# A change to a kernel

A Trainium2 kernel in raw Bass. Each change is traced through the code before it is run; then its result is given, and at the end why.

## The inputs

From the reference program:

~~~python
D_MODEL = 1024
BATCH = 1
SEQ = 256
DEPTH = 2
N_A_LAYERS = DEPTH // 2
N_B_LAYERS = DEPTH - N_A_LAYERS
A_HEADS = 4
A_QK_DIM = D_MODEL // 2 // A_HEADS
A_V_DIM = D_MODEL // A_HEADS
A_CHUNK = 64
GATE_SOFTCAP = 15.0
A_IN_DIM = 2 * A_HEADS * A_QK_DIM + 2 * A_HEADS * A_V_DIM + 2 * A_HEADS
B_GROUPS = ((128, 1), (512, 4), (2048, 16))
N_GROUPS = len(B_GROUPS)
B_HEAD_DIM = 64
B_HEADS = D_MODEL // B_HEAD_DIM
B_BLOCK = 128
REL_BUCKETS = 32
REL_MAX_DIST = 2048
D_FF = 2816
CONV_WIDTH = 3
EPS = 1e-6
kernel_name = "yoco_mlstm_dilated_attn_convffn"
_drawn_inputs = setup_inputs
def setup_inputs(seed: int = 0) -> dict:
    key = jax.random.key(seed)
    ks = jax.random.split(key, 20)
    f32 = jnp.float32
    nrm = lambda k, s, sc: jax.random.normal(k, s, f32) * sc
    att_w = N_GROUPS * B_HEADS * B_HEAD_DIM
    return {
        "x": nrm(ks[0], (BATCH, SEQ, D_MODEL), 1.0),
        "a_norm_g": 1.0 + nrm(ks[1], (N_A_LAYERS, D_MODEL), 0.02),
        "a_w_in": nrm(ks[2], (N_A_LAYERS, D_MODEL, A_IN_DIM), D_MODEL ** -0.5),
        "a_b_if": jnp.concatenate([nrm(ks[3], (N_A_LAYERS, A_HEADS), 0.1),
                                   3.0 + 3.0 * jax.random.uniform(ks[4], (N_A_LAYERS, A_HEADS), f32)], axis=-1),
        "a_hnorm_g": 1.0 + nrm(ks[5], (N_A_LAYERS, A_HEADS, A_V_DIM), 0.02),
        "a_w_out": nrm(ks[6], (N_A_LAYERS, A_HEADS * A_V_DIM, D_MODEL), (A_HEADS * A_V_DIM) ** -0.5),
        "kv_norm_g": 1.0 + nrm(ks[7], (D_MODEL,), 0.02),
        "w_kv": nrm(ks[8], (D_MODEL, 2 * att_w), D_MODEL ** -0.5),
        "b_norm_g": 1.0 + nrm(ks[9], (N_B_LAYERS, D_MODEL), 0.02),
        "b_w_q": nrm(ks[10], (N_B_LAYERS, D_MODEL, att_w), D_MODEL ** -0.5),
        "b_w_out": nrm(ks[11], (N_B_LAYERS, B_HEADS * B_HEAD_DIM, D_MODEL), (B_HEADS * B_HEAD_DIM) ** -0.5),
        "rel_bias": nrm(ks[12], (REL_BUCKETS, N_GROUPS * B_HEADS), 0.5),
        "f_norm_g": 1.0 + nrm(ks[13], (DEPTH, D_MODEL), 0.02),
        "f_w_up": nrm(ks[14], (DEPTH, D_MODEL, 2 * D_FF), D_MODEL ** -0.5),
        "f_conv_w": nrm(ks[15], (DEPTH, CONV_WIDTH, 2 * D_FF), CONV_WIDTH ** -0.5),
        "f_conv_b": nrm(ks[16], (DEPTH, 2 * D_FF), 0.01),
        "f_w_down": nrm(ks[17], (DEPTH, D_FF, D_MODEL), D_FF ** -0.5),
        "final_norm_g": 1.0 + nrm(ks[18], (D_MODEL,), 0.02),
    }
def setup_inputs(seed=0):
    import zlib
    import numpy as np
    out = dict(_drawn_inputs(seed))
    spreads = {}
    factors = {'a_hnorm_g': 4.619,
     'kv_norm_g': 8.0,
     'b_norm_g': 8.0,
     'f_norm_g': 2.861,
     'f_conv_b': 5.929,
     'final_norm_g': 2.901}
    for name, (base, spread) in spreads.items():
        noise = np.random.default_rng([zlib.crc32(name.encode()), seed]).standard_normal(out[name].shape)
        drawn = base * np.exp(spread * noise) if base else spread * noise
        out[name] = __import__('jax').numpy.asarray(drawn.astype(out[name].dtype))
    for name, factor in factors.items():
        out[name] = (out[name] * factor).astype(out[name].dtype)
    return out
~~~

## The kernel

This version passes the check below. Parts that the changes do not touch are left out, as marked.

~~~python
from contextlib import ExitStack
import concourse.bass as bass
import numpy as np
from concourse import mybir
P = 128
D = 1024
S = 256
KD = D // P
NT = S // P
CW = 256
SLOT = KD * CW
RING = 3
AH, DK, DV = 4, 128, 256
# ... lines 14 to 16 left out
NG, BH, DH = 3, 16, 64
HB = CW // DH
NHB = BH // HB
EPS = 1e-6
CAP = 15.0
BUCKETS, MAXD = 32, 2048
GROUPS = ((128, 1), (512, 4), (2048, 16))
DIST = 384
# ... lines 25 to 28 left out
U_QKV, U_BOUT = 50, 86
# ... lines 30 to 33 left out
T_QKV, T_BOUT = 42, 78
T_UP1, T_DOWN1 = 82, 104
E_UP0, E_QKV, E_UP1, E_END = 24, 68, 140, 184
# ... lines 37 to 40 left out
BODY = (("q", 1), ("k", 1), ("q", 2), ("k", 2), ("v", 0), ("v", 1), ("v", 2), ("q", 0), ("k", 0))
U_BODY = 52
# ... lines 43 to 58 left out
def build(nc, xT, vectors, b_if, a_w_in, a_w_out, w_kv, b_w_q, b_w_out, rel_bias, f_w_up,
          f_w_down, onehot, mask, group, out):
    ctx = ExitStack()
    with ctx:
        sems = {}
        def sem(name):
            sems[name] = ctx.enter_context(nc.semaphore(name))
            return sems[name]
        at = [(int(nc.sbuf_base) + 63) // 64 * 64]
        def place(name, shape, dt=F32, arena=None):
            cur = at if arena is None else arena
            n = 4
            for s in shape[1:]:
                n *= s
            t = nc.alloc_sbuf_tensor_at(name, shape, dt, offset=cur[0])
            cur[0] += (n + 63) // 64 * 64
            return t
        raw = [place(f"raw{s}", [P, SLOT]) for s in range(RING)]
        whi = [place(f"whi{s}", [P, KD, CW], F32R) for s in range(RING)]
        wlo = [place(f"wlo{s}", [P, KD, CW], F32R) for s in range(RING)]
        X = place("X", [P, KD, S])
# ... lines 80 to 102 stand in the diff
        hsq = place("hsq", [P, AH, 2, S], F32, ar)
        wg = place("wg", [P, KD, 2 * AH], F32, ar)
        wgh = place("wgh", [P, KD, 2 * AH], F32R, ar)
        wgl = place("wgl", [P, KD, 2 * AH], F32R, ar)
        gtm = place("gtm", [P, NT, 2 * AH], F32, ar)
        qT = place("qT", [P, AH, S], F32, ar)
        kT = place("kT", [P, AH, S], F32, ar)
        Vm = place("Vm", [P, NT, AH * DV], F32, ar)
# ... lines 111 to 115 left out
        gn = place("gn", [AH, S], F32, ar)
        gc = place("gc", [AH, S], F32, ar)
        gm = place("gm", [AH, S], F32, ar)
# ... lines 119 to 124 stand in the diff
        EB = place("EB", [P, AH, S], F32, ar)
        den = place("den", [P, AH, S], F32, ar)
        dinv = place("dinv", [P, AH, S], F32, ar)
        assert ar[0] <= nc.sbuf_usable_end, ar[0]
        hroot = place("hroot", [P, AH, S], F32, [base + 2 * 8192 + 4 * 256])
        hrs = place("hrs", [P, AH, S], F32, [base + 2 * 8192 + 4 * 256 + 4096])
        ar = [base]
        hs = place("hs", [P, KF, 2, S], F32R, ar)
        ub = place("ub", [P, 4, S + 2], F32, ar)
        cb = place("cb", [P, 4, S], F32, ar)
        gb = place("gb", [P, 2, S], F32, ar)
        hb_ = place("hb", [P, 2, S], F32, ar)
# ... lines 137 to 147 stand in the diff
        lsum = place("lsum", [P, 2 * HB], F32, ar)
        linv = place("linv", [P, 2 * HB], F32, ar)
        carry = place("carry", [P, 2], F32, ar)
        assert ar[0] <= nc.sbuf_usable_end, ar[0]
        ar = [base]
        Y = place("Y", [P, KD, S], F32, ar)
        assert at[0] <= nc.sbuf_usable_end
        bank = [ctx.enter_context(nc.psum_tensor(f"bank{b}", [P, 512], F32)) for b in range(3)]
        two = [ctx.enter_context(nc.psum_tensor(f"banks{b}", [P, 1024], F32)) for b in (34, 56)]
        bank += [two[0][:, 0:512], two[0][:, 512:1024], two[1][:, 0:512], two[1][:, 512:1024]]
        bank.append(ctx.enter_context(nc.psum_tensor("bank7", [P, 512], F32)))
        bvd = nc.dram_tensor("bias_by_distance", (NG * BH, DIST), F32, kind="Internal")
        raw_in = [sem(f"raw_in{s}") for s in range(RING)]
        hi_done = [sem(f"hi_done{s}") for s in range(RING)]
        lo_done = [sem(f"lo_done{s}") for s in range(RING)]
        w_used = [sem(f"w_used{s}") for s in range(RING)]
        x_in = [sem("x_in0"), sem("x_in1")]
        v_in, c_in, g_in = sem("v_in"), sem("c_in"), sem("g_in")
        bv_out, bi_in, y_out = sem("bv_out"), [sem(f"bi_in{h}") for h in range(HB)], sem("y_out")
        consts = sem("consts")
        bt_done, bt_copied = sem("bt_done"), sem("bt_copied")
        tile_done = sem("tile_done")
# ... lines 170 to 178 left out
        root_done, rstd_done = sem("root_done"), sem("rstd_done")
# ... lines 180 to 192 left out
        mhi_done, mlo_done = sem("mhi_done"), sem("mlo_done")
        pad_done = sem("pad_done")
        t1_done, cA_done, cB_done = sem("t1_done"), sem("cA_done"), sem("cB_done")
# ... lines 196 to 204 stand in the diff
            return n // RING + i * (step // RING) if step else n // RING
        def ge(eng, s, v):
            if not (isinstance(v, int) and v <= 0):
# ... lines 208 to 213 stand in the diff
        def _(sp):
            def load(n, i, step, src, nk):
                s = n % RING
                if n >= RING:
                    sp.wait_ge(lo_done[s], rnd(n, i, step))
                sp.dma_start(raw[s][:, 0:nk * CW].rearrange("p (k c) -> p k c", c=CW),
                             src).then_inc(raw_in[s], 16)
            def cols(w, c):
                return w.rearrange("(k p) n -> p k n", p=P)[:, :, bass.ds(c, CW)]
            w_in = a_w_in[0]
            for u in range(12):
                load(U_IN + u, 0, 0, cols(w_in, u * CW), KD)
                if u == 0:
                    for half in range(2):
                        ks = slice(4 * half, 4 * half + 4)
                        sp.dma_start(X[:, ks, :], xT[:, ks, :]).then_inc(x_in[half], 16)
            for u in range(4):
                load(U_AOUT + u, 0, 0, cols(a_w_out[0], u * CW), KD)
# ... lines 232 to 246 left out
            def block_unit(n, i, step, hb, kind, g):
                w = b_w_q[0] if kind == "q" else w_kv
                load(n, i, step, cols(w, hb * CW + (g + NG * (kind == "v")) * D), KD)
            block_unit(U_QKV, 0, 0, 0, "q", 0)
            block_unit(U_QKV + 1, 0, 0, 0, "k", 0)
            with sp.Fori(0, NHB - 1) as i:
                for j, (kind, g) in enumerate(BODY):
                    block_unit(U_BODY + j, i, 9, i + 1 if j >= 7 else i, kind, g)
            for j, (kind, g) in enumerate(BODY[:7]):
                block_unit(U_BODY + 27 + j, 0, 0, NHB - 1, kind, g)
            for u in range(4):
                load(U_BOUT + u, 0, 0, cols(b_w_out[0], u * CW), KD)
# ... lines 259 to 263 left out
            sp.wait_ge(y_out, 16 * 4)
            sp.wait_ge(bv_out, 16)
        @block.gpsimd
# ... lines 267 to 283 stand in the diff
                s = n % RING
                pool.wait_ge(hi_done[s], rnd(n, i, step) + 1)
                g.tensor_tensor(wlo[s][:, :, :], raw[s][:, :].rearrange("p (k c) -> p k c", c=CW),
                                whi[s][:, :, :].bitcast(F32), ALU.subtract).then_inc(lo_done[s], 1)
            for n in range(U_IN, 6):
                if n % RING:
                    lo(n)
            pool.wait_ge(dm_exp, 2 * AH)
            g.affine_select(out=EE[:, :, 0:S], in_=EE[:, :, 0:S], compare_op=ALU.is_ge, fill=0.0,
                            base=0, pattern=[[0, AH], [1, S]], channel_multiplier=-1)\
                .then_inc(dm_done, 1)
            g.affine_select(out=EE[:, :, S:384], in_=EE[:, :, S:384], compare_op=ALU.is_ge,
                            fill=0.0, base=0, pattern=[[0, AH], [1, P]], channel_multiplier=-1)\
                .then_inc(dm_done, 1)
            with pool.Fori(0, (U_END - 7) // RING) as i:
                for n in (7, 8):
                    lo(n, i, RING)
        @block.scalar
        def _(act):
            a = nc.scalar
            def hi(n, i=0, step=0):
                s = n % RING
                act.wait_ge(raw_in[s], (rnd(n, i, step) + 1) * 16)
                if n >= RING:
                    act.wait_ge(w_used[s], rnd(n, i, step))
                a.activation(whi[s][:, :, :], raw[s][:, :].rearrange("p (k c) -> p k c", c=CW),
                             ACT.Copy).then_inc(hi_done[s], 1)
            def post(k, q, sets, i=0, dq=0):
# ... lines 312 to 317 left out
                for dst, gain in sets:
                    a.activation(dst[:, bass.ds(k, 1), 0, :], X[:, bass.ds(k, 1), :], ACT.Copy,
                                 scale=vcols[:, bass.ds(k + gain, 1)]).then_inc(xhi_done, 1)
                a.activation(sq[:, q % 2, :], X[:, bass.ds(k, 1), :].rearrange("p a t -> p (a t)"),
                             ACT.Square).then_inc(sq_done, 1)
            def warm_root():
                a.activation(wroot[:, :], epsc[:, :], ACT.Sqrt).then_inc(warm, 1)
            def root_of(s, width, b):
# ... lines 326 to 332 stand in the diff
                a.activation(sig[:, k, :], sig[:, k, :], ACT.Sigmoid).then_inc(sig_done, 1)
            def m_hi(k):
                act.wait_ge(hg_done, k + 1)
                a.activation(xsB[:, k, 0, :], hm[:, k // 2, k % 2, :], ACT.Copy)\
                    .then_inc(mhi_done, 1)
            act.dma_start(vcols[:, :], vectors).then_inc(v_in, 16)
            act.dma_start(wg[:, :, :], a_w_in[0].rearrange("(k p) n -> p k n", p=P)
                          [:, :, 12 * CW:12 * CW + 2 * AH]).then_inc(g_in, 16)
            act.dma_start(bif[:, :], b_if).then_inc(g_in, 16)
            act.dma_start(oh[:], onehot).then_inc(c_in, 16)
# ... lines 343 to 349 stand in the diff
            for k in range(KD):
                post(k, k, ((xsA, V_A),))
            hi(1)
            root_of(0, S + NT, 7)
            hi(2)
            act.wait_ge(g_in, 32)
            a.activation(wgh[:, :, :], wg[:, :, :], ACT.Copy).then_inc(wgh_done, 1)
            for u in range(12):
                if u == 3:
                    act.wait_ge(gseq, 2)
                    a.activation(gt[:, :, :], gz[:, :, :], ACT.Tanh, scale=1.0 / CAP).then_inc(gact, 1)
                    act.wait_ge(gact, 1)
                    a.activation(gp[:, :], gt[:, 1, :], ACT.Exp, scale=-CAP).then_inc(gact, 1)
                    act.wait_ge(gact, 2)
                    a.activation(gl[:, :], gp[:, :], ACT.Ln, bias=onec[0:AH, 0:1])\
                        .then_inc(gact, 1)
                    act.wait_ge(bt_copied, 1)
                    act.dma_start(bvd.ap(), bv[:, :]).then_inc(bv_out, 16)
                    act.wait_ge(gseq, 6)
                    a.activation(gx[:, :], gd[:, :], ACT.Exp).then_inc(gates_done, 1)
                if u == 5:
                    for b in range(2):
                        act.wait_ge(eb_done, b + 1)
                        a.activation(EB[:, 2 * b:2 * b + 2, :],
                                     bank[(3, 7)[b]][:, :].rearrange("p (h t) -> p h t", h=2),
                                     ACT.Copy).then_inc(eb_copied, 1)
# ... lines 376 to 381 left out
                for h in {7: (0, 1), 8: (2,), 9: (3,)}.get(u, ()):
                    act.wait_ge(den_done, h + 1)
                    a.activation(den[:, h, :], bank[7][:, 0:S], ACT.Abs).then_inc(den_abs, 1)
# ... lines 385 to 410 left out
            def ffn(layer, u_up, e_up, u_down, q0, sets, s):
                f0, p0 = 4 * PAIRS * layer, PAIRS * layer
                def first_tap(p, g):
                    for c in range(2):
# ... lines 415 to 418 left out
                        a.activation(cb[:, j, :], ub[:, j, 2:S + 2], ACT.Identity,
                                     scale=conv_col(layer, 2, ch), bias=conv_col(layer, 3, ch))\
# ... lines 421 to 443 left out
                with act.Fori(0, 3) as i:
                    hi(u_down + 3, i, 3)
                    hi(u_down + 4, i, 3)
                    for c in range(2):
                        post(i * 2 + c, q0 + c, sets, i, 2)
                    hi(u_down + 5, i, 3)
                for n in (12, 13):
                    if u_down + n < U_END:
                        hi(u_down + n)
# ... lines 453 to 455 left out
                if u_down + 14 < U_END:
                    hi(u_down + 14)
            ffn(0, U_UP0, E_UP0, U_DOWN0, 16, ((xsA, V_KV), (xsB, V_B)), 1)
# ... lines 459 to 469 stand in the diff
                    act.wait_ge(nmx_done, hb * 8 + (s + 1))
# ... lines 471 to 498 stand in the diff
            for u in range(4):
                if u == 3:
                    warm_root()
# ... lines 502 to 504 left out
                hi(U_BOUT + u + 3)
            ffn(1, U_UP1, E_UP1, U_DOWN1, 32, (), 3)
            root_of(4, S, 6)
        @block.vector
        def _(dve):
            v = nc.vector
            def lo(n, i=0, step=0):
                if n % RING or n >= U_END:
                    return
                dve.wait_ge(hi_done[0], rnd(n, i, step) + 1)
                v.tensor_tensor(wlo[0][:, :, :], raw[0][:, :].rearrange("p (k c) -> p k c", c=CW),
                                whi[0][:, :, :].bitcast(F32), ALU.subtract).then_inc(lo_done[0], 1)
# ... lines 517 to 521 left out
            def post(k, q, x0, sets, i=0, dq=0):
                for m, (dst, gain) in enumerate(sets):
                    dve.wait_ge(xhi_done, x0 + m + 1 + i * (dq * len(sets)))
                    v.scalar_tensor_tensor(dst[:, bass.ds(k, 1), 1, :], X[:, bass.ds(k, 1), :],
                                           vcols[:, bass.ds(k + gain, 1)],
                                           dst[:, bass.ds(k, 1), 0, :].bitcast(F32),
                                           ALU.mult, ALU.subtract).then_inc(xlo_done, 1)
# ... lines 529 to 532 left out
            def gated(k):
# ... lines 534 to 536 left out
                v.scalar_tensor_tensor(hk, hk, col(V_HN + k), sig[:, k, :], ALU.mult, ALU.mult)\
                    .then_inc(hg_done, 1)
            def m_lo(k):
                dve.wait_ge(mhi_done, k + 1)
                v.tensor_tensor(xsB[:, k, 1, :], hm[:, k // 2, k % 2, :],
# ... lines 542 to 548 stand in the diff
                    dve.wait_ge(w_used[n % RING], rnd(n, i, step) + 1)
                else:
                    dve.wait_ge(tile_done, m + 1)
            def residual(k, c, m, n, b, i=0, step=0):
                complete(c, m, n, i, step)
                xk = X[:, bass.ds(k, 1), :].rearrange("p a t -> p (a t)")
                v.tensor_tensor(xk, xk, bank[b][:, 0:S], ALU.add).then_inc(x_new, 1)
# ... lines 556 to 561 left out
            rstd_of(0, S + NT)
            dve.wait_ge(wgh_done, 1)
            v.tensor_tensor(wgl[:, :, :], wg[:, :, :], wgh[:, :, :].bitcast(F32), ALU.subtract)\
                .then_inc(wgl_done, 1)
            for u in range(12):
# ... lines 567 to 573 left out
                if u == 3:
                    dve.wait_ge(bt_done, 1)
                    v.tensor_copy(bv[:, :], bank[6][0:NG * BH, 0:DIST]).then_inc(bt_copied, 1)
# ... lines 577 to 590 left out
                    v.tensor_tensor(gd[:, :], gn[:, :], gm[:, :], ALU.subtract).then_inc(gseq, 1)
                if u == 5:
                    dve.wait_ge(ct_done, 1)
                    v.tensor_copy(cS[:, :, :].rearrange("p s h -> p (s h)"),
                                  bank[4][:, 0:NT * AH]).then_inc(cs_done, 1)
                    dve.wait_ge(cs_done, 1)
                    for h in range(AH):
                        dve.wait_ge(mb_done, 2 * (h // 2) + 2)
                        m = bank[5 + h // 2][:, (h % 2) * S:(h % 2 + 1) * S]
                        v.tensor_scalar(EE[:, h, 0:S], m, cS[:, 0, h:h + 1], 0.0,
                                        ALU.subtract, ALU.max).then_inc(ee_done, 1)
                        v.tensor_scalar(EE[:, h, S:384], m[:, P:S], cS[:, 1, h:h + 1], 0.0,
                                        ALU.subtract, ALU.max).then_inc(ee_done, 1)
# ... lines 604 to 610 left out
                for h in {7: (0, 1), 8: (2,), 9: (3,)}.get(u, ()):
# ... lines 612 to 615 left out
                    v.reciprocal(dinv[:, h, :], den[:, h, :]).then_inc(dinv_done, 1)
# ... lines 617 to 635 left out
                for c in range(2):
                    t = 2 * u + c
                    complete(c, T_IN + u, U_IN + u)
                    ps = bank[t % 3][:, 0:S]
# ... lines 640 to 654 left out
            def outproj(u0, t0, q0, x0, sets):
                acc_clear(q0)
                for u in range(4):
                    lo(u0 + u + 2)
                    for c in range(2):
                        residual(2 * u + c, c, t0 + u, u0 + u, c)
                    for c in range(2):
                        dve.wait_ge(x_new, q0 + 2 * u + c + 1 - KD)
                        post(2 * u + c, q0 + 2 * u + c, x0 + 2 * u + c, sets)
            outproj(U_AOUT, T_AOUT, 8, 8, ((xsA, V_F0),))
            def ffn(layer, u_up, t_up, u_down, t_down, q0, x0, sets, s):
# ... lines 666 to 673 left out
                def taps(p, g):
                    for c in range(2):
                        j = 2 * g + c
                        dve.wait_ge(t1_done, 4 * p + (f0 + j + 1))
                        v.scalar_tensor_tensor(cb[:, j, :], ub[:, j, 1:S + 1],
                                               conv_col(layer, 1, p * 2 + (KF * g + c)),
                                               cb[:, j, :], ALU.mult, ALU.add).then_inc(cA_done, 1)
                    for c in range(2):
                        j = 2 * g + c
                        dve.wait_ge(cA_done, 4 * p + (f0 + j + 1))
                        v.scalar_tensor_tensor(cb[:, j, :], ub[:, j, 0:S],
                                               conv_col(layer, 0, p * 2 + (KF * g + c)),
                                               cb[:, j, :], ALU.mult, ALU.add).then_inc(cB_done, 1)
# ... lines 687 to 720 left out
                def column(i, n, ii, step, last):
# ... lines 722 to 724 left out
                    m = 6 if last else 0
                    for c in range(2):
                        residual(i * 2 + c, c, i + t_down, n + 2, 4 + c, ii, step)
                    for c in range(2):
                        dve.wait_ge(x_new, q0 + m + c + 1 - KD + ii * (0 if last else 2))
                        post(i * 2 + c, q0 + m + c, x0 + (m + c) * len(sets), sets, ii,
                             0 if last else 2)
# ... lines 732 to 737 stand in the diff
                hb = NHB - 1 if last else i
                def evac(j, c):
                    read_qkv(n0 + j, i, step, hb * 9 + (2 + j), 2 + j, c, *BODY[j])
                def biased(s):
                    h, tt = divmod(s, 2)
                    w = P * (1 + tt)
                    dve.wait_ge(sc_done, hb * 8 + (s + 1))
                    if tt == 0:
                        dve.wait_ge(bi_in[h], hb * 16 + 16)
# ... lines 747 to 753 stand in the diff
                        scale=1.0, scalar=-3e38, op0=ALU.add, op1=ALU.max,
                        accum_out=mxx[:, s:s + 1]).then_inc(smax_done, 1)
# ... lines 756 to 783 stand in the diff
                    evac(j, 0)
                    evac(j, 1)
                biased(0)
# ... lines 787 to 814 stand in the diff
                if kind == "q":
                    o = v.scalar_tensor_tensor(
                        QT[:, g, c, :].rearrange("p (a t) -> p a t", a=NT)[:, :, ::-1],
                        ps.rearrange("p (a t) -> p a t", a=NT), DH ** -0.5,
                        rstd[:, 0:S].rearrange("p (a t) -> p a t", a=NT), ALU.mult, ALU.mult)
# ... lines 820 to 826 stand in the diff
            for u in range(2):
                if u:
                    lo(U_QKV + u + 2)
# ... lines 830 to 834 left out
            outproj(U_BOUT, T_BOUT, 24, 32, ((xsB, V_F1),))
            ffn(1, U_UP1, T_UP1, U_DOWN1, T_DOWN1, 32, 40, (), 3)
            rstd_of(4, S)
            for k in range(KD):
                v.scalar_tensor_tensor(Y[:, k, :], X[:, k, :], col(V_FIN + k), rstd[:, 0:S],
                                       ALU.mult, ALU.mult).then_inc(yn_done, 1)
        @block.tensor
        def _(pe):
            t_ = nc.tensor
            def three(ps, hi_w, lo_w, hi_x, lo_x, first, last):
                t_.matmul(ps, hi_w, hi_x, start=first, stop=False)
                t_.matmul(ps, hi_w, lo_x, start=False, stop=False)
                return t_.matmul(ps, lo_w, hi_x, start=False, stop=last)
            def unit(n, xs, banks, i=0, step=0, ks=(0, KD), ktot=KD, wait_bank=(), k_wait=None,
                     token_major=False):
                s = n % RING
                pe.wait_ge(lo_done[s], rnd(n, i, step) + 1)
# ... lines 852 to 854 left out
                for k, c in order:
# ... lines 856 to 859 left out
                    cs = slice(c * P, (c + 1) * P)
                    first, last = k == 0, k == ktot - 1
                    kk = k - k0
                    if token_major:
                        ps = bank[banks[c]][:, 0:CW]
                        t_.matmul(ps, xs[:, k, 0, cs], whi[s][:, kk, :], start=first, stop=False)
                        t_.matmul(ps, xs[:, k, 0, cs], wlo[s][:, kk, :], start=False, stop=False)
                        mm = t_.matmul(ps, xs[:, k, 1, cs], whi[s][:, kk, :], start=False,
                                       stop=last)
                    else:
                        mm = three(bank[banks[c]][:, 0:S], whi[s][:, kk, cs], wlo[s][:, kk, cs],
                                   xs[:, k, 0, :], xs[:, k, 1, :], first, last)
                    if (k, c) == order[-1]:
                        mm.then_inc(w_used[s], 1)
                    elif last:
                        mm.then_inc(tile_done, 1)
            def sums(s, b, tokens):
                pe.wait_ge(acc_done, 8 * (s + 1))
                mm = t_.matmul(bank[b][:, 0:S], ones[:], acc[:, :], start=True, stop=True)
                if tokens:
                    for tt in range(NT):
# ... lines 881 to 887 stand in the diff
                unit(U_IN + u, xsA, [t % 3, (t + 1) % 3], wait_bank=waits,
                     k_wait=(lambda k: pe.wait_ge(xlo_done, k + 1)) if u == 0 else None,
                     token_major=4 <= u < 8)
                if u == 0:
                    sums(0, 7, True)
                if u == 1:
                    pe.wait_ge(wgl_done, 1)
                    for tt in range(NT):
                        ps = bank[3][:, tt * 2 * AH:(tt + 1) * 2 * AH]
                        ts_ = slice(tt * P, (tt + 1) * P)
                        for k in range(KD):
                            t_.matmul(ps, xsA[:, k, 0, ts_], wgh[:, k, :], start=k == 0, stop=False)
                            t_.matmul(ps, xsA[:, k, 0, ts_], wgl[:, k, :], start=False, stop=False)
                            mm = t_.matmul(ps, xsA[:, k, 1, ts_], wgh[:, k, :], start=False,
                                           stop=k == KD - 1)
                    mm.then_inc(gates_ps, 1)
                if u == 2:
                    pe.wait_ge(c_in, 64)
                    t_.matmul(bank[6][0:NG * BH, 0:DIST], rb[:, :], oh[:, :], start=True,
                              stop=False)
                    t_.matmul(bank[6][0:NG * BH, 0:DIST], gs[:, :], mk[:, :], start=False,
                              stop=True).then_inc(bt_done, 1)
                    pe.wait_ge(gtm_done, 2)
                    for j in range(2):
                        for tt in range(NT):
                            mm = t_.transpose(bank[4][0:AH, j * S + tt * P:j * S + (tt + 1) * P],
                                              gtm[:, tt, j * AH:(j + 1) * AH], ident[:])
                    mm.then_inc(gtt_done, 1)
                if u == 4:
                    pe.wait_ge(gates_done, 1)
                    for st in range(NT):
                        mm = t_.transpose(bank[4][:, st * AH:(st + 1) * AH],
                                          gc[:, st * P:(st + 1) * P], ident[0:AH, 0:AH])
                    mm.then_inc(ct_done, 1)
# ... lines 922 to 924 left out
                    for h in range(AH):
                        mm = t_.matmul(bank[(3, 7)[h // 2]][:, (h % 2) * S:(h % 2 + 1) * S],
                                       sel[:, h, :], gx[:, :], start=True, stop=True)
                        if h % 2:
                            mm.then_inc(eb_done, 1)
# ... lines 930 to 938 left out
                for h in {6: (0, 1), 7: (2,), 8: (3,)}.get(u, ()):
# ... lines 940 to 946 left out
                    for c in range(2):
                        cs = slice(h * DV + c * P, h * DV + (c + 1) * P)
                        t_.matmul(b[:, c * S:(c + 1) * S], Vm[:, 0, cs], SD[:, h, 0:S],
                                  start=True, stop=False)
                        mm = t_.matmul(b[:, c * S + P:(c + 1) * S], Vm[:, 1, cs],
                                       SD[:, h, S:384], start=False, stop=True)
                    mm.then_inc(num_done, 1)
                if u in (7, 9):
                    for h in (0, 1) if u == 7 else (2, 3):
                        pe.wait_ge(hsq_done, h + 1)
                        ps = bank[3 + h // 2][:, (h % 2) * S:(h % 2 + 1) * S]
                        t_.matmul(ps, ones[:], hsq[:, h, 0, :], start=True, stop=False)
                        mm = t_.matmul(ps, ones[:], hsq[:, h, 1, :], start=False, stop=True)
                        if h % 2:
                            mm.then_inc(hss_done, 1)
            def outproj(u0, e0, xs, k_wait, q0):
                pe.wait_ge(ev_done, e0)
                for u in range(4):
                    unit(u0 + u, xs, [0, 1],
                         wait_bank=[(x_new, q0 - KD + 2 * u + c - 1) for c in range(2)] if u else (),
                         k_wait=None if u else k_wait)
# ... lines 968 to 990 left out
            outproj(U_AOUT, E_UP0, xsB, lambda k: pe.wait_ge(mlo_done, k + 1), 8)
            ffn(U_UP0, E_UP0, U_DOWN0, 0, xsA, 8, 16, 1)
            def tile_of(n, i, step, ev, u, c, kind, k_wait=None):
                s = n % RING
                if c == 0:
                    pe.wait_ge(lo_done[s], rnd(n, i, step) + 1)
                pe.wait_ge(ev_done, ev + (c - 2))
                ps = bank[(2 * u + c) % 3][:, 0:CW]
                cs = slice(c * P, (c + 1) * P)
                xs = xsB if kind == "q" else xsA
                for k in range(KD):
                    if k_wait and c == 0:
                        k_wait(k)
                    first, last = k == 0, k == KD - 1
                    if kind == "v":
                        t_.matmul(ps, xs[:, k, 0, cs], whi[s][:, k, :], start=first, stop=False)
                        t_.matmul(ps, xs[:, k, 0, cs], wlo[s][:, k, :], start=False, stop=False)
                        mm = t_.matmul(ps, xs[:, k, 1, cs], whi[s][:, k, :], start=False, stop=last)
                    else:
                        mm = three(ps, whi[s][:, k, cs], wlo[s][:, k, cs], xs[:, k, 0, :],
                                   xs[:, k, 1, :], first, last)
                mm.then_inc(w_used[s] if c else tile_done, 1)
            def block(i, step, last):
                n0 = U_BODY + (27 if last else 0)
                hb = NHB - 1 if last else i
                def tile(j, c):
                    tile_of(n0 + j, i, step, hb * 18 + (E_QKV + 2 * (2 + j)), 2 + j, c, BODY[j][0])
                def scores(s):
                    h, tt = divmod(s, 2)
                    rows = slice((h % 2) * DH, (h % 2 + 1) * DH)
                    w = P * (1 + tt)
                    if s == 0:
                        pe.wait_ge(ev_done, hb * 18 + (E_QKV + 12))
                    else:
                        pe.wait_ge(smax_done, hb * 8 + s)
                    for g in range(NG):
                        mm = t_.matmul(two[0][:, g * w:(g + 1) * w],
                                       QT[rows, g, h // 2, tt * P:(tt + 1) * P],
                                       KT[rows, g, h // 2, 0:w], start=True, stop=True)
# ... lines 1030 to 1066 stand in the diff
                scores(0)
                for m in range(6):
                    tile(4 + m // 2, m % 2)
                    scores(m + 1)
                    turned(m)
                if not last:
# ... lines 1073 to 1075 left out
                if not last:
                    tile(7, 1)
                mixed(0)
                mixed(1)
                turned(7)
                if not last:
# ... lines 1082 to 1091 stand in the diff
                            (lambda k: pe.wait_ge(xlo_done, 16 + 2 * k + 2)) if u == 0 else None)
                if u == 0:
                    sums(2, 7, True)
# ... lines 1095 to 1101 stand in the diff
    def cols(a):
        return np.asarray(a).reshape(-1, P).T
    g = {n: np.asarray(a) for n, a in inputs.items()}
    vectors = [g["a_norm_g"], g["kv_norm_g"], g["b_norm_g"], g["f_norm_g"][0], g["f_norm_g"][1],
# ... lines 1106 to 1128 left out
~~~

## The check

Each version is built for the chip and then run in the instruction-level simulator with its race detector on. The run must end, and the outputs must be finite and agree with the reference within bounds. A version can fail by a data race, a semaphore race, a deadlock, NaN or inf, wrong values, a read of memory that it has not written, or a refusal by the build. The simulator fills memory that was never written with NaN and refuses most reads of bytes that still belong to an earlier tile.

## Change 1, to the kernel above

~~~diff
--- before.py
+++ after.py
@@ -80,23 +80,15 @@
         xsA = place("xsA", [P, KD, 2, S], F32R)
         xsB = place("xsB", [P, KD, 2, S], F32R)
         ident = place("ident", [P, P])
-        anti = place("anti", [P, P])
         ones = place("ones", [P, P])
-        sel = place("sel", [AH, AH, P])
         vcols = place("vcols", [P, V_END])
         acc = place("acc", [P, S])
         sq = place("sq", [P, 2, S])
-        root = place("root", [P, S + NT])
         rstd = place("rstd", [P, S + NT])
         bif = place("bif", [AH, 2])
         epsc = place("epsc", [P, 1])
         onec = place("onec", [P, 1])
         wroot = place("wroot", [P, 1])
-        bv = place("bv", [NG * BH, DIST])
-        oh = place("oh", [BUCKETS, DIST])
-        mk = place("mk", [NG, DIST])
-        gs = place("gs", [NG, NG * BH])
-        rb = place("rb", [BUCKETS, NG * BH])
         base = at[0]
         ar = [base]
         hm = place("hm", [P, AH, 2, S], F32, ar)
@@ -119,6 +111,12 @@
         gd = place("gd", [AH, S], F32, ar)
         gx = place("gx", [AH, S], F32, ar)
         gones = place("gones", [AH, S], F32, ar)
+        sel = place("sel", [AH, AH, P], F32, ar)
+        bv = place("bv", [NG * BH, DIST], F32, ar)
+        oh = place("oh", [BUCKETS, DIST], F32, ar)
+        mk = place("mk", [NG, DIST], F32, ar)
+        gs = place("gs", [NG, NG * BH], F32, ar)
+        rb = place("rb", [BUCKETS, NG * BH], F32, ar)
         cS = place("cS", [P, NT, AH], F32, ar)
         EE = place("EE", [P, AH, 384], F32, ar)
         SD = place("SD", [P, AH, 384], F32, ar)
@@ -137,11 +135,12 @@
         ar = [base]
         QT = place("QT", [P, NG, 2, S], F32, ar)
         KT = place("KT", [P, NG, 2, S], F32, ar)
-        Va = place("Va", [P, NT, NG, CW], F32, ar)
-        PT = place("PT", [P, HB, 9, P], F32, ar)
-        Bi = place("Bi", [P, HB, NG, S], F32, ar)
+        Vh = place("Vh", [P, NT, NG, CW], F32R, ar)
+        Vl = place("Vl", [P, NT, NG, CW], F32R, ar)
+        PTh = place("PTh", [P, HB, NG, 3, P], F32R, ar)
+        PTl = place("PTl", [P, HB, NG, 3, P], F32R, ar)
+        Bi = place("Bi", [P, 2, NG, S], F32, ar)
         SB = place("SB", [P, 2, NG * S], F32, ar)
-        ohb = place("ohb", [P, NT, CW], F32, ar)
         aTs = place("aTs", [P, KD, 2, S], F32R, ar)
         nmx = place("nmx", [P, 2 * HB], F32, ar)
         mxx = place("mxx", [P, 2 * HB], F32, ar)
@@ -196,9 +195,10 @@
         silu_done, mul_done = sem("silu_done"), sem("mul_done")
         hhi_done, hlo_done = sem("hhi_done"), sem("hlo_done")
         sc_done, smax_done, nmx_done = sem("sc_done"), sem("smax_done"), sem("nmx_done")
-        exp_done, tr_done, pt_done = sem("exp_done"), sem("tr_done"), sem("pt_done")
-        pv_done, linv_done, o_done = sem("pv_done"), sem("linv_done"), sem("o_done")
-        flip_done, ahi_done, alo_done = sem("flip_done"), sem("ahi_done"), sem("alo_done")
+        exp_done, linv_done, p_done = sem("exp_done"), sem("linv_done"), sem("p_done")
+        tr_done, pthi_done, ptlo_done = sem("tr_done"), sem("pthi_done"), sem("ptlo_done")
+        vhi_done, pv_done = sem("vhi_done"), sem("pv_done")
+        ahi_done, alo_done = sem("ahi_done"), sem("alo_done")
         yn_done = sem("yn_done")
         block = ctx.enter_context(nc.Block())
         def rnd(n, i=0, step=0):
@@ -208,6 +208,16 @@
                 eng.wait_ge(s, v)
         def col(c):
             return vcols[:, c:c + 1]
+        def head_out(hb, h, part):
+            rows = slice((h % 2) * DH, (h % 2 + 1) * DH)
+            dst = aTs[rows, bass.ds(hb * 2 + h // 2, 1), part, :]\
+                .rearrange("p a (b t) -> p (a b) t", b=NT)
+            src = bank[(7, 4)[h // 2]][rows, (h % 2) * S:(h % 2 + 1) * S]\
+                .rearrange("p (b t) -> p b t", b=NT)[:, :, ::-1]
+            return dst, src
+        def n_v(n):
+            last, j = divmod(n - U_BODY, 27)
+            return last * 18 + 2 * (j - 4)
         def conv_col(layer, tap, ch):
             return vcols[:, bass.ds(ch + (V_CONV + (4 * layer + tap) * 2 * KF), 1)]
         @block.sync
@@ -267,17 +277,14 @@
         def _(pool):
             g = nc.gpsimd
             g.memset(ident[:], 0.0).then_inc(consts, 1)
-            g.memset(anti[:], 0.0).then_inc(consts, 1)
             g.memset(sel[:], 0.0).then_inc(consts, 1)
             g.memset(ones[:], 1.0).then_inc(consts, 1)
             g.memset(epsc[:], EPS).then_inc(consts, 1)
             g.memset(onec[:], 1.0).then_inc(consts, 1)
             g.memset(gones[:], 1.0).then_inc(consts, 1)
-            pool.wait_ge(consts, 7)
+            pool.wait_ge(consts, 6)
             g.affine_select(out=ident[:], in_=ident[:], compare_op=ALU.not_equal, fill=1.0, base=0,
                             pattern=[[-1, P]], channel_multiplier=1).then_inc(consts, 1)
-            g.affine_select(out=anti[:], in_=anti[:], compare_op=ALU.not_equal, fill=1.0,
-                            base=-(P - 1), pattern=[[1, P]], channel_multiplier=1).then_inc(consts, 1)
             g.affine_select(out=sel[:], in_=sel[:], compare_op=ALU.not_equal, fill=1.0, base=0,
                             pattern=[[-1, AH], [0, P]], channel_multiplier=1).then_inc(consts, 1)
             def lo(n, i=0, step=0):
@@ -326,7 +333,7 @@
                 act.wait_ge(ss_done, s + 1)
                 if s:
                     act.wait_ge(rstd_done, s)
-                a.activation(root[:, 0:width], bank[b][:, 0:width], ACT.Sqrt, bias=epsc[:, 0:1],
+                a.activation(rstd[:, 0:width], bank[b][:, 0:width], ACT.Sqrt, bias=epsc[:, 0:1],
                              scale=1.0 / D).then_inc(root_done, 1)
             def gate(k):
                 act.wait_ge(ev_done, 16 + k + 1)
@@ -343,7 +350,7 @@
             act.dma_start(mk[:], mask).then_inc(c_in, 16)
             act.dma_start(gs[:], group).then_inc(c_in, 16)
             act.dma_start(rb[:], rel_bias).then_inc(c_in, 16)
-            act.wait_ge(consts, 10)
+            act.wait_ge(consts, 8)
             warm_root()
             hi(0)
             act.wait_ge(v_in, 16)
@@ -459,11 +466,9 @@
             def block(i, step, last):
                 n0 = U_BODY + (27 if last else 0)
                 hb = NHB - 1 if last else i
-                for h in range(HB):
-                    if h == 0:
-                        act.wait_ge(bv_out, 16)
+                def load_bias(h):
                     src = bass.AP(bvd, (hb * HB + h) * DIST, [[1, P], [BH * DIST, NG], [1, S]])
-                    act.dma_start(Bi[:, h, :, :], src).then_inc(bi_in[h], 16)
+                    act.dma_start(Bi[:, h % 2, :, :], src).then_inc(bi_in[h], 16)
                 def soft(s):
                     h, tt = divmod(s, 2)
                     w = NG * P * (1 + tt)
@@ -471,28 +476,52 @@
                     a.activation(SB[:, s % 2, 0:w], SB[:, s % 2, 0:w], ACT.Exp,
                                  bias=nmx[:, s:s + 1], accum_out=lsum[:, s:s + 1])\
                         .then_inc(exp_done, 1)
-                def a_hi(c):
-                    act.wait_ge(flip_done, hb * 2 + (c + 1))
-                    a.activation(aTs[:, bass.ds(hb * 2 + c, 1), 0, :], bank[3][:, 0:S]
-                                 .rearrange("p (a t) -> p a t", a=1), ACT.Copy)\
-                        .then_inc(ahi_done, 1)
+                def v_hi(j, c):
+                    if c:
+                        act.wait_ge(w_used[(n0 + j) % RING], rnd(n0 + j, i, step) + 1)
+                    else:
+                        act.wait_ge(tile_done, hb * 9 + (T_QKV + 2 + j + 1))
+                    a.activation(Vh[:, c, BODY[j][1], :], bank[(2 * (2 + j) + c) % 3][:, 0:S],
+                                 ACT.Copy, scale=rstd[:, S + c:S + c + 1]).then_inc(vhi_done, 1)
+                def p_hi(s):
+                    h, tt = divmod(s, 2)
+                    act.wait_ge(tr_done, hb * 8 + (s + 1))
+                    a.activation(PTh[:, h, :, tt:2 * tt + 1, :],
+                                 two[1][:, 0:NG * (1 + tt) * P]
+                                 .rearrange("p (g b q) -> p g b q", g=NG, b=1 + tt), ACT.Copy)\
+                        .then_inc(pthi_done, 1)
+                def a_hi(h):
+                    act.wait_ge(pv_done, hb * HB + (h + 1))
+                    a.activation(*head_out(hb, h, 0), ACT.Copy).then_inc(ahi_done, 1)
+                act.wait_ge(bv_out, 16)
+                load_bias(0)
+                load_bias(1)
                 for j in range(4):
                     hi(n0 + j + 3, i, step)
-                for m in range(3):
-                    soft(2 * m)
-                    soft(2 * m + 1)
-                    hi(n0 + 4 + m + 3, i, step)
-                soft(6)
+                soft(0)
+                for m in range(6):
+                    v_hi(4 + m // 2, m % 2)
+                    soft(m + 1)
+                    if m in (0, 2):
+                        load_bias(m // 2 + 2)
+                    p_hi(m)
+                    if m % 2:
+                        hi(n0 + 4 + m // 2 + 3, i, step)
                 soft(7)
+                p_hi(6)
                 if not last:
                     hi(n0 + 7 + 3, i, step)
+                p_hi(7)
                 a_hi(0)
+                a_hi(1)
                 if not last:
                     hi(n0 + 8 + 3, i, step)
-                a_hi(1)
+                a_hi(2)
+                a_hi(3)
             hi(U_QKV + 3)
             root_of(2, S + NT, 7)
             hi(U_QKV + 4)
+            act.wait_ge(rstd_done, 3)
             with act.Fori(0, NHB - 1) as i:
                 block(i, 9, False)
             block(0, 0, True)
@@ -542,7 +571,7 @@
                                 xsB[:, k, 0, :].bitcast(F32), ALU.subtract).then_inc(mlo_done, 1)
             def rstd_of(s, width):
                 dve.wait_ge(root_done, s + 1)
-                v.reciprocal(rstd[:, 0:width], root[:, 0:width]).then_inc(rstd_done, 1)
+                v.reciprocal(rstd[:, 0:width], rstd[:, 0:width]).then_inc(rstd_done, 1)
                 dve.wait_ge(rstd_done, s + 1)
             def complete(c, m, n, i=0, step=0):
                 if c:
@@ -732,6 +761,7 @@
                 with dve.Fori(0, 3) as i:
                     column(i, u_down, i, 3, False)
                 column(3, u_down + 9, 0, 0, True)
+            dve.wait_ge(bv_out, 16)
             ffn(0, U_UP0, T_UP0, U_DOWN0, T_DOWN0, 16, 16, ((xsA, V_KV), (xsB, V_B)), 1)
             def block(i, step, last):
                 n0 = U_BODY + (27 if last else 0)
@@ -747,7 +777,7 @@
                     if s >= 2:
                         dve.wait_ge(tr_done, hb * 8 + (s - 1))
                     v.memset(carry[:, s % 2:s % 2 + 1], 0.0)
-                    bb = Bi[:, h, :, :] if tt else Bi[:, h, :, P:S]
+                    bb = Bi[:, h % 2, :, :] if tt else Bi[:, h % 2, :, P:S]
                     v.tensor_tensor_reduce(
                         out=SB[:, s % 2, 0:NG * w].rearrange("p (g f) -> p g f", g=NG),
                         in0=two[0][:, 0:NG * w].rearrange("p (g f) -> p g f", g=NG), in1=bb,
@@ -756,28 +786,25 @@
                     dve.wait_ge(smax_done, hb * 8 + (s + 1))
                     v.tensor_scalar(nmx[:, s:s + 1], mxx[:, s:s + 1], -1.0, None, ALU.mult)\
                         .then_inc(nmx_done, 1)
-                def pt_copy(s):
+                def normed(s):
+                    w = NG * P * (1 + s % 2)
+                    dve.wait_ge(exp_done, hb * 8 + (s + 1))
+                    v.reciprocal(linv[:, s:s + 1], lsum[:, s:s + 1]).then_inc(linv_done, 1)
+                    dve.wait_ge(linv_done, hb * 8 + (s + 1))
+                    v.tensor_scalar(SB[:, s % 2, 0:w], SB[:, s % 2, 0:w], linv[:, s:s + 1], None,
+                                    ALU.mult).then_inc(p_done, 1)
+                def p_lo(s):
                     h, tt = divmod(s, 2)
-                    w = NG * (1 + tt)
-                    dve.wait_ge(tr_done, hb * 8 + (s + 1))
-                    v.tensor_copy(PT[:, h, 3 * tt:3 * tt + w, :].rearrange("p b q -> p (b q)"),
-                                  two[1][:, 0:w * P]).then_inc(pt_done, 1)
-                def normed(h):
-                    dve.wait_ge(exp_done, hb * 8 + (2 * h + 2))
-                    v.reciprocal(linv[:, 2 * h:2 * h + 2], lsum[:, 2 * h:2 * h + 2])\
-                        .then_inc(linv_done, 1)
-                    dve.wait_ge(linv_done, hb * HB + (h + 1))
-                    dve.wait_ge(pv_done, hb * HB + (h + 1))
-                    for tt in range(NT):
-                        v.tensor_scalar(ohb[:, tt, h * DH:(h + 1) * DH],
-                                        bank[(7, 4)[h % 2]][:, tt * DH:(tt + 1) * DH],
-                                        linv[:, 2 * h + tt:2 * h + tt + 1], None, ALU.mult)\
-                            .then_inc(o_done, 1)
-                def a_lo(c):
-                    dve.wait_ge(ahi_done, hb * 2 + (c + 1))
-                    v.tensor_tensor(aTs[:, bass.ds(hb * 2 + c, 1), 1, :],
-                                    bank[3][:, 0:S].rearrange("p (a t) -> p a t", a=1),
-                                    aTs[:, bass.ds(hb * 2 + c, 1), 0, :].bitcast(F32), ALU.subtract)\
+                    dve.wait_ge(pthi_done, hb * 8 + (s + 1))
+                    v.tensor_tensor(PTl[:, h, :, tt:2 * tt + 1, :],
+                                    two[1][:, 0:NG * (1 + tt) * P]
+                                    .rearrange("p (g b q) -> p g b q", g=NG, b=1 + tt),
+                                    PTh[:, h, :, tt:2 * tt + 1, :].bitcast(F32), ALU.subtract)\
+                        .then_inc(ptlo_done, 1)
+                def a_lo(h):
+                    dve.wait_ge(ahi_done, hb * HB + (h + 1))
+                    dst, src = head_out(hb, h, 1)
+                    v.tensor_tensor(dst, src, head_out(hb, h, 0)[0].bitcast(F32), ALU.subtract)\
                         .then_inc(alo_done, 1)
                 for j in range(4):
                     lo(n0 + j + 2, i, step)
@@ -787,28 +814,31 @@
                 for m in range(6):
                     if m % 2 == 0:
                         lo(n0 + 4 + m // 2 + 2, i, step)
+                    normed(m)
                     evac(4 + m // 2, m % 2)
                     biased(m + 1)
-                    pt_copy(m)
+                    p_lo(m)
                 if not last:
                     lo(n0 + 7 + 2, i, step)
+                normed(6)
                 biased(7)
-                pt_copy(6)
+                p_lo(6)
                 if not last:
                     evac(7, 0)
+                normed(7)
+                if not last:
                     evac(7, 1)
-                normed(0)
-                normed(1)
-                pt_copy(7)
+                p_lo(7)
                 if not last:
                     lo(n0 + 8 + 2, i, step)
+                a_lo(0)
+                a_lo(1)
+                if not last:
                     evac(8, 0)
-                normed(2)
-                normed(3)
-                a_lo(0)
+                a_lo(2)
+                a_lo(3)
                 if not last:
                     evac(8, 1)
-                a_lo(1)
             def read_qkv(n, i, step, m, u, c, kind, g):
                 complete(c, m + T_QKV, n, i, step)
                 ps = bank[(2 * u + c) % 3][:, 0:S]
@@ -820,7 +850,9 @@
                 elif kind == "k":
                     o = v.tensor_tensor(KT[:, g, c, :], ps, rstd[:, 0:S], ALU.mult)
                 else:
-                    o = v.tensor_scalar(Va[:, c, g, :], ps, rstd[:, S + c:S + c + 1], None, ALU.mult)
+                    dve.wait_ge(vhi_done, (n_v(n) + c + 1) + (i * 6 if step else 0))
+                    o = v.scalar_tensor_tensor(Vl[:, c, g, :], ps, rstd[:, S + c:S + c + 1],
+                                               Vh[:, c, g, :].bitcast(F32), ALU.mult, ALU.subtract)
                 o.then_inc(ev_done, 1)
             lo(U_QKV + 2)
             rstd_of(2, S + NT)
@@ -881,7 +913,7 @@
                         mm = t_.matmul(bank[b][:, S + tt:S + tt + 1], acc[:, tt * P:(tt + 1) * P],
                                        ones[:, 0:1], start=True, stop=True)
                 mm.then_inc(ss_done, 1)
-            pe.wait_ge(consts, 10)
+            pe.wait_ge(consts, 8)
             for u in range(12):
                 t = 2 * u
                 waits = [(ev_done, t + c - 2) for c in range(2)]
@@ -1030,37 +1062,29 @@
                     mm.then_inc(sc_done, 1)
                 def turned(s):
                     tt = s % 2
-                    pe.wait_ge(exp_done, hb * 8 + (s + 1))
+                    pe.wait_ge(p_done, hb * 8 + (s + 1))
                     if s:
-                        pe.wait_ge(pt_done, hb * 8 + s)
+                        pe.wait_ge(ptlo_done, hb * 8 + s)
                     for b in range(NG * (1 + tt)):
                         mm = t_.transpose(two[1][:, b * P:(b + 1) * P],
                                           SB[:, s % 2, b * P:(b + 1) * P], ident[:])
                     mm.then_inc(tr_done, 1)
                 def mixed(h):
-                    pe.wait_ge(pt_done, hb * 8 + (2 * h + 2))
+                    pe.wait_ge(ptlo_done, hb * 8 + (2 * h + 2))
                     if h == 0:
                         pe.wait_ge(ev_done, hb * 18 + (E_QKV + 18))
-                    elif h == 1:
+                    elif h == 2:
                         pe.wait_ge(smax_done, hb * 8 + 8)
-                    else:
-                        pe.wait_ge(o_done, hb * 8 + (2 * h - 2))
-                    for tt in range(NT):
-                        blocks = [(g, 0, g) for g in range(NG)] if tt == 0 else \
-                            [(g, kt, 3 + 2 * g + kt) for g in range(NG) for kt in range(NT)]
-                        for m, (g, kt, b) in enumerate(blocks):
-                            mm = t_.matmul(bank[(7, 4)[h % 2]][:, tt * DH:(tt + 1) * DH],
-                                           PT[:, h, b, :], Va[:, kt, g, h * DH:(h + 1) * DH],
-                                           start=m == 0, stop=m == len(blocks) - 1)
+                    b, o = bank[(7, 4)[h // 2]], (h % 2) * S
+                    cs = slice(h // 2 * P, (h // 2 + 1) * P)
+                    for g in range(NG):
+                        for kt in range(NT):
+                            ps = b[:, o + kt * P:o + S]
+                            ph, pl = (x[:, h, g, 2 * kt:2 + kt, :].rearrange("p b q -> p (b q)")
+                                      for x in (PTh, PTl))
+                            mm = three(ps, Vh[:, kt, g, cs], Vl[:, kt, g, cs], ph, pl,
+                                       g == kt == 0, g == NG - 1 and kt == 1)
                     mm.then_inc(pv_done, 1)
-                def flipped(c):
-                    pe.wait_ge(o_done, hb * 8 + (4 * c + 4))
-                    if c:
-                        pe.wait_ge(alo_done, hb * 2 + 1)
-                    for tt in range(NT):
-                        mm = t_.matmul(bank[3][:, tt * P:(tt + 1) * P],
-                                       ohb[:, tt, c * P:(c + 1) * P], anti[:], start=True, stop=True)
-                    mm.then_inc(flip_done, 1)
                 for j in range(4):
                     tile(j, 0)
                     tile(j, 1)
@@ -1082,10 +1106,8 @@
                     tile(8, 0)
                 mixed(2)
                 mixed(3)
-                flipped(0)
                 if not last:
                     tile(8, 1)
-                flipped(1)
             for u in range(2):
                 for c in range(2):
                     tile_of(U_QKV + u, 0, 0, E_QKV + 2 * u, u, c, "qk"[u],
@@ -1095,7 +1117,7 @@
             with pe.Fori(0, NHB - 1) as i:
                 block(i, 9, False)
             block(0, 0, True)
-            outproj(U_BOUT, E_UP1, aTs, lambda k: pe.wait_ge(alo_done, k + 1), 24)
+            outproj(U_BOUT, E_UP1, aTs, lambda k: pe.wait_ge(alo_done, 2 * k + 2), 24)
             ffn(U_UP1, E_UP1, U_DOWN1, PAIRS, xsB, 32, 32, 3)
             sums(4, 6, False)
 def laid_out(inputs):
~~~

### Trace

1. The diff, hunk by hunk.
- Persistent arena: `anti`, `sel`, `root`, `bv`, `oh`, `mk`, `gs`, `rb` leave it, so `base` moves down.
- mLSTM arena: `sel`, `bv`, `oh`, `mk`, `gs`, `rb` are placed after `gones`.
- Attention arena: `Va`, `PT` become `Vh`/`Vl`, `PTh`/`PTl` (F32R). `Bi` has 2 slots, and `ohb` goes.
- Semaphores: new `p_done`, `pthi_done`, `ptlo_done`, `vhi_done`; gone `pt_done`, `o_done`, `flip_done`.
- New `head_out` (banks 7 and 4, halves of `aTs`) and `n_v`.
- Pool: `consts` 7→6 and 10→8.
- `root_of` and `rstd_of` work in place on `rstd`.
- ACT block: `load_bias`, `v_hi`, `p_hi`, `a_hi(h)`, `wait_ge(rstd_done, 3)`.
- DVE: `wait_ge(bv_out, 16)`, `normed(s)`, `p_lo`, `a_lo(h)`, `Vl`.
- PE: `turned` and `mixed` rewritten, `flipped` removed, outproj waits `alo_done >= 2k+2`.

2. `consts`. Six memsets give 6, and two `affine_select` calls give 8. Both waits match.

3. Space, bytes per partition.
- Persistent: raw, whi, wlo 73728; X 8192; xsA and xsB 32768; ident and ones 1024; acc 1024; sq 2048; rstd 1088; four small tiles 256. That is 120128 plus `vcols`, whose size `V_END` is left out.
- Attention arena: QT and KT 12288, Vh and Vl 12288, PTh and PTl 36864, Bi 6144, SB 6144, aTs 16384, small tiles 320. That is 90432.
- The sum is 210560 plus `vcols`. The conv columns alone need 8·44 = 352 columns, 1408 bytes, giving 211968; the gain columns come on top.
- The Trainium skill, "SBUF — State Buffer", gives about 208 KiB usable, 212992 bytes. Six gain vectors add 192 bytes, so the total is near 212.2 K. It fits by under 1 KiB if no other columns exist, and the moves out of the persistent arena are what buy that.
- The mLSTM arena gains what the persistent arena lost, minus `anti` and `root`, so its end moves down.

4. Moved constants now share bytes with later arenas.
- `hroot` and `hrs` sit at base+17408..25600, inside the early tiles. The moved tiles come after `qT`, `kT` and `Vm`, far above that.
- `oh`, `mk`, `gs`, `rb` are read at PE `u == 2`, and `sel` at `u == 4`. The FFN writes follow through `w_used` waits on later PE units.
- `bv` is read by the DMA that raises `bv_out`. DVE now waits on it before `ffn(0…)`. ACT's FFN writes follow DVE semaphores, but those lines are left out.

5. In-place `rstd`. Could the Sqrt overwrite `rstd` while DVE still reads the previous one?
- `root_of(s)` waits `ss_done >= s+1`, raised by `sums` on PE, and `rstd_done >= s`.
- For s=1, PE passes `pe.wait_ge(ev_done, e0)` in outproj before that `sums`, which covers the evacuations that read `rstd`.
- For s=3, `ev_done >= E_UP1` covers the `Vl` reads, and each `Vl` waits on `vhi_done`, which covers ACT's scale reads.
- For s=2 and s=4, the readers are FFN evacuations in lines left out, and `sums` follows residuals of the down projection.
- `v_hi` reads `rstd` only after `wait_ge(rstd_done, 3)`.

6. `v_hi` counts.
- `n_v`: in the loop, n−52 = 4, 5, 6 gives 0, 2, 4, plus c+1+6i. In the last block, n−52 = 31 gives `divmod` (1,4), so 18+c+1 = 19. Three trips of 6 give 18, which agrees.
- The tile wait for hb=0, j=4 is 42+2+4+1 = 49. DVE's `complete` uses m = 6+42, waiting 49. Same count.
- The bank is (2(2+j)+c)%3 on both engines. DVE reads it after `vhi_done`, and PE reuses it after `ev_done`. No two engines meet in it.

7. Deadlock over m.
- PE runs tile(m), scores(m+1), turned(m). ACT runs v_hi(m), soft(m+1), p_hi(m). DVE runs normed(m), evac(m), biased(m+1), p_lo(m).
- m=0: tile → v_hi → evac. normed(0) needs soft(0), which was issued earlier. scores(1) needs smax 1. biased(1) → soft(1). turned(0) needs p_done 1. Then p_hi(0) → p_lo(0).
- m=2: biased(3) needs `tr_done >= 2`, from turned(1), earlier on PE.
- m=5 has the same shape.
- In the tail, the PE lines 1073–1075 are left out; scores(7) and turned(6) belong there. mixed(0) needs ptlo 2 and ev_done. a_hi(h) → a_lo(h) follow `pv_done`. No printed cycle appears.

8. `Bi` with two slots.
- `load_bias(2)` writes slot 0 after soft(1). Slot 0 was last read by biased(1).
- `act.wait_ge(nmx_done, hb*8+2)` in soft(1) precedes the DMA. `nmx` follows `smax_done >= 2`, so that read has completed.
- `load_bias(3)` follows soft(3) in the same way. The next block's loads 0 and 1 follow soft(7), after nmx 8.
- `bi_in[h]` rises 16 per block, matching `hb*16+16`.

9. PSUM in `mixed`: bank 7 holds heads 0 and 1, bank 4 holds heads 2 and 3.
- DVE's `a_lo(0)` reads `bank[7][0:64, 0:256]`, and its only wait is `ahi_done >= 1`, behind `pv_done >= 1`.
- mixed(1) writes `b[:, 256:512]` of bank 7. The stationary operand `Vh[:, kt, g, cs]` has 128 columns, so it writes all 128 partitions, quadrants 0 and 1 included.
- mixed(1) waits only on `ptlo_done >= 4`, long met. The old `o_done` wait is gone, and nothing waits on `ahi_done` or `alo_done`.
- ACT's `a_hi(0)` reads the same bank after `pv_done >= 1` and p_hi(7). p_hi(7) waits `tr_done >= 8`, and turned(7) follows mixed(1) on PE. The Trainium skill, "TensorE: Matmul & The Clock Gate", says matmuls complete in program order. So a_hi(0), and a_lo(0) behind it, come after mixed(1). Bank 7 is closed.
- Bank 4 is different. PE issues mixed(2) then mixed(3) back to back. mixed(3) waits `ptlo_done >= 8` only.
- ACT's `a_hi(2)` waits `pv_done >= hb*4+3`. Its other predecessor, `hi(n0+11)`, waits on an earlier `w_used`, and is absent in the last block.
- a_hi(2) reads `bank[4][0:64, 0:256]` while mixed(3)'s 18 matmuls write columns 256:512 of the same bank and quadrants. No semaphore joins them.
- The Trainium skill, "PSUM — Partial Sum Buffer", states that disjoint columns of one bank × quadrant still collide.

10. Remaining places.
- a_hi(1) on rows 64:128 against a_lo(0) on rows 0:64 use different quadrants.
- The next block's scores into bank 4 (s=1, columns 512:768 of `two[0]`) wait `smax_done`, which DVE raises after a_lo(3).
- Accumulation flags: `first` clears the bank's `has_written` bits, not its data, and writes all 256 columns of that head, and the heads run in sequence. The PT index is tt0→0, tt1→1,2, so kt=0 reads 0:2 and kt=1 reads 2:3, which is consistent.
- `alo_done >= 2k+2` matches two heads per chunk.

11. Weighing. Counts, waits and layouts close. The space total sits under the limit by a thin margin that unseen `V_END` could break, which would be met first but is not shown. The printed lines show one unordered pair in every block: `a_hi(2)`, with `a_lo(2)` behind it, reading bank 4 while mixed(3) writes the other half. The forecast is a PSUM bank conflict in the first attention block. A pass would need the detector to let disjoint columns through.

Verdict before the run: it fails with a data race (chance of passing: 35 in 100).

### Result

The version failed with a data race.

~~~text
PsumBankConflict: PSUM bank conflict (core 0): Activation READ(banks34) and the earlier PE WRITE(banks34) both use PSUM bank 4, partitions 0-31, and nothing orders them: the earlier instruction is PE instruction #4719 and engine Activation is only synchronized with PE instructions through #4701.
Prior Instruction I-6890 :  PE Matmult out=[dt.float32@banks34_set+896:[[1024, 128], [1, 128]]] in=[dt.float32r@PTh_114_set+4480:[[4608, 128], [1, 128]], dt.float32r@Vl_113_set+1408:[[1536, 128], [1, 128]]] start_tensor_calc=False stop_tensor_calc=True tile_size=(128, 128) tile_position=(0, 0)  update:S[pv_done]++1
Current Instruction I-1448 : ACT Activation wait:S[pv_done]>=15 out=[dt.float32r@aTs_118_set+3584:[[4096, 64], [1, 256]]] in=[dt.float32@banks34_set+639:[[1024, 64], [128, 2], [-1, 128]], 0, 1, 0] func=ActivationFunctionType.Copy  update:S[ahi_done]++1
~~~

## Trying a fix

Step 9 found this pair: `pv_done>=15` is `a_hi(2)` at `hb` 3, reading from `banks34` +639, and PE's write at +896 is the last matmul of `mixed(3)`. The conflict is on bank 4. The cure is to wait until both heads of a bank are written, `pv_done>=16` here.

~~~diff
--- before.py
+++ after.py
@@ -492,5 +492,5 @@
                         .then_inc(pthi_done, 1)
                 def a_hi(h):
-                    act.wait_ge(pv_done, hb * HB + (h + 1))
+                    act.wait_ge(pv_done, hb * HB + (h // 2 * 2 + 2))
                     a.activation(*head_out(hb, h, 0), ACT.Copy).then_inc(ahi_done, 1)
                 act.wait_ge(bv_out, 16)
~~~

`a_hi(2)` now waits for `mixed(3)`, and `a_lo(2)` follows through `ahi_done`. No cycle arises: `mixed(3)` needs `ptlo_done` 8, which DVE raises before any `a_lo`, from `p_hi(7)`, which ACT issues before any `a_hi`. Earlier blocks were held by `hi(n0 + 8 + 3)`, behind `tile(8, 1)`. No count or size changes. The remaining risk is a fault after the last block, in the output projection or the values, which the stop hid; a pass is likely. Chance of passing: 90 in 100.

The patched version passed the check.

The pass confirms that no second fault lay behind the stop, for this check; the patched version was not run on a chip. The one changed wait cures the fault: `a_hi(2)` cannot read bank 4 until `mixed(3)` has finished. It gives up only the overlap of `a_hi(2)` with `mixed(3)`, which was itself the fault. The wait of `a_hi(0)` also rises, but `turned(7)` already ordered it after `mixed(1)`.

## Why change 1 failed

The Trainium skill, "PSUM — Partial Sum Buffer", states that two engines in one bank × quadrant collide even at disjoint columns, so an overlap on a chip (not run) would raise the collision error and could corrupt the read.

Before the change, heads shared banks 7 and 4 too, but `mixed(h)` for h above 1 waited on `o_done`, which DVE raised after reading head h − 2 from that bank. The change puts heads 2 and 3 in bank 4 and drops that wait, so in the last block the read of head 2 and the matmuls of head 3 are ordered neither way.

The trace in hindsight. Step 9 decided it, naming `a_hi(2)` against `mixed(3)` in bank 4.
Step 9, "waits on an earlier `w_used`", is false: for i = 0, `hi(63)` waits `w_used[0] >= 21`, raised by unit 60, `tile(8, 1)`, after `mixed(3)`.
Step 11, "in every block" and "in the first attention block", is false: only the last block, hb = 3, has the pair unordered.
Step 9, "nothing waits on `ahi_done` or `alo_done`", holds for `mixed` only: `a_lo` waits on `ahi_done`, and the output projection waits on `alo_done`.
Step 1 puts the change of `consts` from 10 to 8 under Pool, but those waits are ACT's and PE's; the counts are right.
The results settle the space doubt of step 3, since the build fitted, and show that the detector objects to disjoint columns. Step 3, "Six gain vectors add 192 bytes", counts one too few: the code names seven (`V_A`, `V_HN`, `V_KV`, `V_B`, `V_F0`, `V_F1`, `V_FIN`), 224 bytes, which still fits. Steps 3, 4, 5 and 7 rested partly on left-out lines; the patched version's pass shows no fault there.

To carry over. When two results share a PSUM bank and a 32-partition quadrant, even at different columns, check that the read of the first and the matmuls of the second are ordered: either the reader waits for those matmuls, or they wait for the reader. Check it separately in a peeled last block, where an `if not last` call may have carried the ordering in the loop trips.
